# A change to a kernel

A Trainium2 kernel in raw Bass for eight cores. Each change is traced through the code before it is run; then its result is given, and at the end why.

## The inputs

From the reference program:

~~~python
D_MODEL = 1024
BATCH = 8
SEQ = 4096
DEPTH = 2
GRID_W = 64
CTX_LEN = 256
CHUNK = 128
A_HEADS = 4
A_HEAD_DIM = 128
A_W = A_HEADS * A_HEAD_DIM
B_GROUPS = 4
B_GROUP_DIM = 128
B_W = B_GROUPS * B_GROUP_DIM
AB_IN = 3 * A_W + 2 * B_W
AB_OUT = A_W + B_W
C_HEADS = 16
C_KV_HEADS = 4
C_GROUP = C_HEADS // C_KV_HEADS
C_HEAD_DIM = 64
C_Q_W = C_HEADS * C_HEAD_DIM
C_KV_W = C_KV_HEADS * C_HEAD_DIM
C_IN = 2 * C_Q_W + 2 * C_KV_W
WINDOW = 128
Q_BLOCK = 128
ROPE_BASE = 10000.0
NORM_EPS = 1e-6
NEG_INF = -1e30
N_EVEN = (DEPTH + 1) // 2
N_ODD = DEPTH // 2
def setup_inputs(seed: int = 0) -> dict:
    key = jax.random.key(seed)
    ks = jax.random.split(key, 16)
    def nrm(k, shape, s):
        return jax.random.normal(k, shape, jnp.float32) * s
    return {
        'x': nrm(ks[0], (BATCH, SEQ, D_MODEL), 1.0),
        'c': nrm(ks[1], (BATCH, D_MODEL), 1.0),
        'ctx': nrm(ks[2], (BATCH, CTX_LEN, D_MODEL), 1.0),
        'c_ctx': nrm(ks[3], (D_MODEL,), 1.0),
        'norm_g': 1.0 + nrm(ks[4], (DEPTH, D_MODEL), 0.02),
        'ada_w': nrm(ks[5], (DEPTH, D_MODEL, 3 * D_MODEL), 0.5 * D_MODEL ** -0.5),
        'ada_b': nrm(ks[6], (DEPTH, 3 * D_MODEL), 0.02),
        'w_in_ab': nrm(ks[7], (N_EVEN, D_MODEL, AB_IN), D_MODEL ** -0.5),
        'v_norm_g': 1.0 + nrm(ks[8], (N_EVEN, A_W), 0.02),
        'spatial_w': nrm(ks[9], (N_EVEN, A_HEADS, CHUNK, CHUNK), CHUNK ** -0.5),
        'spatial_b': 1.0 + nrm(ks[10], (N_EVEN, A_HEADS, CHUNK), 0.02),
        'w_out_ab': nrm(ks[11], (N_EVEN, AB_OUT, D_MODEL), AB_OUT ** -0.5),
        'w_in_c': nrm(ks[12], (N_ODD, D_MODEL, C_IN), D_MODEL ** -0.5),
        'sink_logit': nrm(ks[13], (N_ODD, C_HEADS), 0.5),
        'w_out_c': nrm(ks[14], (N_ODD, C_Q_W, D_MODEL), C_Q_W ** -0.5),
        'final_g': 1.0 + nrm(ks[15], (D_MODEL,), 0.02),
    }
~~~

## The kernel

This version passes the check below. Parts that the changes do not touch are left out, as marked.

~~~python
import numpy as np
import concourse.bass as bass
import concourse.mybir as mybir
from concourse.bass_utils import run_bass_kernel_spmd
F32 = mybir.dt.float32
BF16 = mybir.dt.bfloat16
AF = mybir.ActivationFunctionType
ALU = mybir.AluOpType
D = 1024
S = 4096
LC = 256
NT = S // 128
EPS = 1e-6
class Count:
# ... lines 15 to 26 left out
    def done(self, name, key):
        return self.step(name, key, 1)
    def landed(self, name, key, slot):
        return self.step(name + str(slot), key, 16)
    def at(self, name, key):
        where, value = self.known.get((name, key), (name, 1))
        return self.sem(where), value
# ... lines 34 to 39 left out
class Banks:
    def __init__(self, nc, known):
# ... lines 42 to 46 left out
        self.full = [nc.alloc_semaphore("full_%d" % i) for i in range(12)]
        self.free = [nc.alloc_semaphore("free_%d" % i) for i in range(12)]
        self.uses = [0] * 12
    def take(self, key, bank):
        n = self.uses[bank]
        self.uses[bank] = n + 1
        self.now[key] = (bank, n)
        return bank, n
    def of(self, key):
        return self.known.get(key, (0, 0))
    def filled(self, key):
        bank, n = self.of(key)
        return self.full[bank], n + 1
    def emptied(self, key):
        bank, n = self.of(key)
        return self.free[bank], n + 1
class Map:
    def __init__(self, nc, lo, size):
        self.nc, self.at, self.end = nc, lo, lo + size
    def t(self, name, shape, dt=F32):
        n = int(np.prod(shape[1:])) * (2 if dt == BF16 else 4)
        off = (self.at + 31) // 32 * 32
        assert off + n <= self.end, (name, off, n, self.end)
        self.at = off + n
        return self.nc.alloc_sbuf_tensor_at("s_" + name, list(shape), dt, offset=off)
    def sub(self, size):
        off = (self.at + 31) // 32 * 32
        assert off + size <= self.end, (off, size, self.end)
        self.at = off + size
        return Map(self.nc, off, size)
    def again(self):
        return Map(self.nc, self.at, self.end - self.at)
def ap(t, off, dims, p0=0, n=128):
    base = 0
    if type(t) is Bank:
        t, base = t.t, t.base
    row = int(np.prod(list(t.shape)[1:]))
    return bass.AP(t, p0 * row + base + off, [[row, n]] + [list(d) for d in dims])
PERM = np.array([p if p < 64 else 191 - p for p in range(128)])
def _tables():
    tb = {}
    tb["ident"] = np.eye(128, dtype=np.float32)
    r2 = np.arange(2)[:, None, None, None]
# ... lines 90 to 115 left out
    kk = np.arange(256)[None, :]
    be = 2 * np.pi * ((nn * kk) % 256) / 256.0
# ... lines 118 to 133 left out
def build(known):
    nc = bass.Bass("TRN2", target_bir_lowering=False)
    C = Count(nc, known[0])
    P = Banks(nc, known[1])
    def din(name, shape):
        return nc.dram_tensor(name, list(shape), F32, kind="ExternalInput")
# ... lines 140 to 150 left out
    d_xb = nc.dram_tensor("xb_scratch", [S, 512], BF16, kind="Internal")
    d_sgb = nc.dram_tensor("sgb_scratch", [128, 4, S], BF16, kind="Internal")
    d_yT = nc.dram_tensor("yT_scratch", [128, 8, S], BF16, kind="Internal")
    d_out = nc.dram_tensor("out", [S, D], F32, kind="ExternalOutput")
    lo = (nc.sbuf_base + 31) // 32 * 32
    M = Map(nc, lo, nc.sbuf_usable_end - lo)
    identF, identB, onesF = M.t("identF", [128, 128]), M.t("identB", [128, 128], BF16), M.t("onesF", [128, 128])
# ... lines 158 to 165 left out
    xd = [M.t("xd%d" % i, [128, D], BF16) for i in range(2)]
# ... lines 167 to 174 left out
    GT = [a.t("GT%d" % g, [128, 32, 128], BF16) for g in range(4)]
    syb = [a.t("syb0", [128, S], BF16)]
# ... lines 177 to 180 left out
    vhc = [a.t("vhc%d" % i, [128, 512], BF16) for i in range(2)]
# ... lines 182 to 194 left out
    winc = ek.again().t("winc", [128, 5, 8, 512], BF16)
# ... lines 196 to 198 left out
    st6 = [r.t("st6_%d" % i, [128, 12]) for i in range(2)]
    r0 = r.again()
    xt = [r.t("xt%d" % i, [128, D]) for i in range(4)]
    xn = [r.t("xn%d" % i, [128, D], BF16) for i in range(4)]
    stg = [r.t("stg%d" % i, [128, D]) for i in range(2)]
    r1 = r.again()
    hT = [r.t("hT%d" % i, [128, 8, 512], BF16) for i in range(2)]
    r2 = r.again()
# ... lines 207 to 210 left out
    ya = [r.t("ya%d" % i, [128, 512], BF16) for i in range(3)]
    sgo = [r.t("sgo%d" % i, [128, 512], BF16) for i in range(3)]
# ... lines 213 to 218 stand in the diff
    awst0 = [b.t("awst%d" % i, [128, 8, 256]) for i in range(4)]
    woutc = wo1
    b = r0.again()
    XR = [b.t("XR%d" % i, [128, 8, 512], BF16) for i in range(3)]
    XR.append(r1.again().t("XR3", [128, 8, 512], BF16))
    b = Map(nc, r1.at + 8192, p1_end - r1.at - 8192)
    TT = [b.t("TT%d" % i, [128, 32, 130], BF16) for i in range(2)]
    syb += [b.t("syb%d" % i, [128, S], BF16) for i in (1, 2)]
    b = r0.again()
# ... lines 228 to 239 stand in the diff
    on_t = [b.t("on0", [128, 256])]
    assert b.at <= r0.at
    b = wk.again()
    x1t = [b.t("x1t%d" % i, [128, D]) for i in range(6)]
    yTg = [b.t("yTg%d" % i, [128, 8, 256], BF16) for i in range(2)]
    t1 = [b.t("ra%d" % i, [128, 512]) for i in range(2)]
    t2 = [b.t("rb%d" % i, [128, 512]) for i in range(2)]
    b = Map(nc, r1.at, rk.end - r1.at)
# ... lines 248 to 280 stand in the diff
            extra += [("wt", k)] + ([("wlt", k + 2)] if k < 6 else [])
        extra += [("wcl", 0), ("wcl", 1)]
        for i in range(20):
            extra += [("wc", i)] + ([("wcl", i + 2)] if i < 18 else [])
        main = []
        for m in range(8):
            for j in range(4):
# ... lines 288 to 293 stand in the diff
            main.append(("mix", (m, 3)))
        first, rest = main[:24], main[24:]
        out = [("norm", t) for t in range(4)] + [("turn", (0, h)) for h in range(4)] + first
        done = 0
        for i, s_ in enumerate(rest):
            out.append(s_)
# ... lines 300 to 312 stand in the diff
    B_STEPS = (("QK", 0), ("QK", 1), ("PV", 0), ("QK", 2), ("PV", 1), ("QK", 3), ("PV", 2), ("PV", 3), ("ogT", 0),
               ("out", 0), ("fin", 0))
    def steps_3():
        at_a, at_b, out = {}, {}, []
        def a_next(t):
            i = at_a.get(t, 0)
            if 0 <= t < NT and i < len(A_STEPS):
                at_a[t] = i + 1
                out.append((A_STEPS[i], t))
# ... lines 322 to 337 left out
    S1, S2, SL = steps_1(), steps_2(), steps_3()
# ... lines 339 to 364 left out
    rope_n = {}
    for w, k in SL:
# ... lines 367 to 372 stand in the diff
        def take(key, banks=(0, 1, 2, 3, 4, 5), which=0):
            z, n = P.take(key, banks[ring[which] % len(banks)])
            ring[which] += 1
            return z, n
        def ada(l, cb):
            z, n = take(("ada", l, cb))
# ... lines 379 to 384 left out
            i.then_inc(P.full[z], 1)
        def modT_of(l, q, mod):
            z, n = take(("modT", l, q))
            e.wait_ge(*P.emptied(("ada", l, 7)))
# ... lines 389 to 392 left out
            i.then_inc(P.full[z], 1)
        def bcast(key, mod, p0, c0):
            z, n = take(key)
            e.wait_ge(*P.emptied(("ada", key[1], 11)))
            e.wait_ge(*C.at("ones", 0))
            e.wait_ge(P.free[z], n)
            e.matmul(out=P.f[z][:], lhsT=onesF[p0:p0 + 1, :], rhs=mod[p0:p0 + 1, c0:c0 + 512], start=True, stop=True
                     ).then_inc(P.full[z], 1)
# ... lines 401 to 415 left out
        def turn_pair(key, j_of, xs, ks, nt):
            z, n = take(key, (6, 7), 1)
            e.wait_ge(P.free[z], n)
            for i, k in enumerate(ks):
                for j, x_ in enumerate(xs):
                    o = i * nt + j * 128
                    last = e.transpose(out=P.b[z][:, o:o + 128], in_=x_[:, k * 128:(k + 1) * 128], identity=identB[:])
            last.then_inc(P.full[z], 1)
        e.wait_ge(*C.at("ident", 0))
        for cb in range(8):
# ... lines 426 to 435 left out
        for w, k in S1:
# ... lines 437 to 454 left out
            elif w in ("gb", "ga", "u"):
                m, c = k
                blk = {"gb": 4, "ga": 2, "u": 0}[w]
# ... lines 458 to 500 left out
            elif w == "cz":
# ... lines 502 to 508 left out
                i.then_inc(P.full[z], 1)
            elif w == "cf":
# ... lines 511 to 515 left out
                e.matmul(out=P.f[z][:, 0:256], lhsT=fc[:, 256:384], rhs=ZT[k][:, 256:512], start=False, stop=True
                         ).then_inc(P.full[z], 1)
            elif w == "co":
# ... lines 519 to 525 left out
                for kk in range(8):
                    i = e.matmul(out=P.f[z][:], lhsT=yTc[:, kk, j * 128:(j + 1) * 128], rhs=woutc[:, kk, cb * 512:(cb + 1) * 512],
                                 start=kk == 0, stop=kk == 7)
                i.then_inc(P.full[z], 1)
# ... lines 530 to 535 left out
        e.wait_ge(*C.at("tpad", 0))
        for w, (g, i) in S2:
# ... lines 538 to 543 stand in the diff
                        e.wait_ge(*P.emptied(("S1", g, jc)))
            else:
                e.wait_ge(*P.emptied(("M2", g, i)))
            e.wait_ge(P.free[z], n)
            if w == "S1":
                for jj in range(8):
                    for r2 in range(2):
                        r_ = slice(64 * r2, 64 * r2 + 64)
                        i_ = e.matmul(out=P.f[z][:, r2 * 512 + jj * 64:r2 * 512 + (jj + 1) * 64], lhsT=XR[i][r_, jj, g * 128:(g + 1) * 128],
                                      rhs=tab1[r_, i * 8 + jj, :], start=True, stop=True)
            elif w == "M2":
                for s in range(8):
                    i_ = e.matmul(out=P.f[z][:, s * 128:(s + 1) * 128], lhsT=GT[g][:, 8 * i + s, :], rhs=fc[:, 0:128], start=True, stop=True)
            else:
                for s in range(8):
# ... lines 559 to 563 left out
                    i_ = e.matmul(out=P.f[z][64:127, o:o + 128], lhsT=T_[:, sl, 2:65], rhs=tab2[:, t0 + 256:t0 + 384], start=False, stop=True)
            i_.then_inc(P.full[z], 1)
        for i in range(4):
# ... lines 567 to 597 stand in the diff
                    e.wait_ge(*C.at("yl", k))
                if k == 0:
                    e.wait_ge(*C.at("wsx", 7))
                for cb in range(2):
                    z, n = P.take(("op", k, cb), Z[n_z % 2])
                    n_z += 1
                    e.wait_ge(P.free[z], n)
                    for kk in range(8):
                        i = e.matmul(out=P.f[z][:], lhsT=yTg[k // 2 % 2][:, kk, k % 2 * 128:(k % 2 + 1) * 128],
                                     rhs=wout[:, kk, cb * 512:(cb + 1) * 512], start=kk == 0, stop=kk == 7)
                    i.then_inc(P.full[z], 1)
            elif w == "turn":
                z, n = P.take(("lhT", k), X[n_x % 2])
                n_x += 1
                e.wait_ge(*C.at("xnl", k))
# ... lines 613 to 615 left out
                i.then_inc(P.full[z], 1)
            elif w in ("q0", "q1", "kv", "g0", "g1"):
                if w == "q0":
                    e.wait_ge(*P.emptied(("lhT", k)))
                blk = {"q0": 0, "q1": 1, "kv": 2, "g0": 3, "g1": 4}[w]
# ... lines 621 to 625 left out
                i.then_inc(P.full[z], 1)
            elif w == "qk":
# ... lines 628 to 631 left out
                for h in range(16):
                    r0 = 64 * (h // 8)
                    i = e.transpose(out=P.b[z][r0:r0 + 64, (h % 8) * 128:(h % 8 + 1) * 128], in_=qr[k % 2][:, h * 64:(h + 1) * 64],
                                    identity=identB[:])
                i.then_inc(P.full[z], 1)
                z, n = P.take(("kT", k), X[n_x % 2])
# ... lines 638 to 640 left out
                for kh in range(4):
                    i = e.transpose(out=P.b[z][:, kh * 128:(kh + 1) * 128], in_=ap(krd[k % 2], kh * 128, [[1, 128]]), identity=identB[:])
                i.then_inc(P.full[z], 1)
            elif w == "QK":
                t, kh = k
                c4 = 4 * (kh % 2)
                if kh == 0:
                    e.wait_ge(*P.emptied(("qT", t)))
# ... lines 649 to 655 stand in the diff
                    e.wait_ge(P.free[z], n)
                    lhs = kcT[:, kh, idx, :] if kind == "c" else kTd[:, kh, idx, :]
                    e.matmul(out=P.f[z][:], lhsT=lhs, rhs=qT[t % 3][:, c4:c4 + 4, :], start=True, stop=True).then_inc(P.full[z], 1)
            elif w == "PV":
                t, kh = k
                bl = blocks(t)
                z, n = P.take(("pv", t, kh), 6)
# ... lines 663 to 676 left out
                i.then_inc(P.full[z], 1)
            elif w == "ogT":
# ... lines 679 to 685 left out
                i.then_inc(P.full[z], 1)
# ... lines 687 to 697 left out
    def act(e):
# ... lines 699 to 708 left out
        for w, k in S1:
# ... lines 710 to 735 left out
            elif w in ("gx", "gc"):
# ... lines 737 to 742 left out
                e.copy(out=dst[:, cb * 512:(cb + 1) * 512], in_=P.f[z][:]).then_inc(P.free[z], 1)
            elif w in ("cnorm", "cfin"):
# ... lines 745 to 751 left out
                e.activation(out=xd[k][:], in_=cxt[k][:], func=AF.Square, accum_out=ssc[k][:, 0:1]).then_inc(*C.done("sqc", (l, k)))
            elif w == "cxb":
                z, n = P.of((w, k))
                e.wait_ge(*P.filled((w, k)))
                e.copy(out=xbc[k][:], in_=P.f[z][:]).then_inc(P.free[z], 1)
            elif w == "cgb":
                silu((w, k), sgbc[k], 256)
            elif w == "cz":
                z, n = P.of((w, k))
                e.wait_ge(*P.filled((w, k)))
                e.copy(out=ZT[k][:], in_=P.f[z][:]).then_inc(P.free[z], 1)
        for w, (g, i) in S2:
            if w == "S1" and i < 3:
                z, n = P.of((w, g, i))
# ... lines 766 to 771 stand in the diff
                if g >= 2:
                    e.wait_ge(*P.filled(("S2", g - 2, i)))
                e.copy(out=ap(TT[g % 2], 8 * i * 130 + 2, [[130, 8], [1, 128]]), in_=ap(P.f[z], 0, [[128, 8], [1, 128]])
# ... lines 775 to 787 stand in the diff
                e.wait_ge(*P.filled(("kv", k)))
                if k >= 4:
                    e.wait_ge(*P.filled(("pv", k - 3, 3)))
                e.copy(out=ap(Vp, k % NR * 260, [[65, 4], [1, 64]]), in_=ap(P.f[z], 256, [[64, 4], [1, 64]])).then_inc(*C.done("V", k))
            elif w in ("g0", "g1"):
                gb = int(w[1])
                z, n = P.of((w, k))
# ... lines 795 to 799 left out
            elif w == "qk":
# ... lines 801 to 804 left out
                e.copy(out=ap(qT[k % 3], 0, [[1, 1024]]), in_=P.b[z][:]).then_inc(P.free[z], 1)
# ... lines 806 to 821 left out
    def dve(e):
# ... lines 823 to 830 left out
        def ada(l, cb, dst):
# ... lines 832 to 852 left out
        def turned(key, l, xc, dst, ks, nt):
            z, n = P.of(key)
            e.wait_ge(*C.at("mods", (l, xc)))
            e.wait_ge(*P.filled(key))
            for i, k in enumerate(ks):
                o = e.tensor_scalar(out=dst[:, k, 0:nt], in0=P.b[z][:, i * nt:(i + 1) * nt], scalar1=AB[l][:, xc, k:k + 1],
                                    scalar2=AB[l][:, xc, 8 + k:9 + k], op0=ALU.mult, op1=ALU.add)
            o.then_inc(P.free[z], 1)
        def stats(key, tag, s):
            z, n = P.of(key)
            e.wait_ge(*P.filled(key))
            e.bn_stats(out=s[:, 0:6], in_=P.f[z][:]).then_inc(*C.done("bn", tag))
            e.wait_ge(*C.at("bn", tag))
            e.bn_aggr(out=s[:, 6:8], in_=s[:, 0:6]).then_inc(*C.done("ba", tag))
        def centred(key, tag, s, dst):
            z, n = P.of(key)
            e.wait_ge(*C.at("ba", tag))
            e.wait_ge(*C.at("vrs", tag))
            e.tensor_scalar(out=dst[:], in0=P.f[z][:], scalar1=s[:, 6:7], scalar2=s[:, 9:10], op0=ALU.subtract, op1=ALU.mult
                            ).then_inc(P.free[z], 1)
        e.wait_ge(*C.at("ident", 0))
        e.tensor_copy(out=identB[:], in_=identF[:]).then_inc(*C.done("identB", 0))
        e.wait_ge(*C.at("sc", 0))
        scdup_of(0)
        for cb in range(8):
# ... lines 878 to 886 left out
        for w, k in S1:
# ... lines 888 to 957 left out
            elif w == "wo":
                e.wait_ge(*C.at("wsl", k))
                e.wait_ge(*P.emptied(("gc", 0, 1)))
                e.wait_ge(*C.at("tabs", "fc"))
                e.tensor_tensor(out=woutc[:, k, :], in0=stg[k % 2][:], in1=gc0[:], op=ALU.mult).then_inc(*C.done("woutc", k))
            elif w in ("cnorm", "cfin"):
                l = 0 if w == "cnorm" else 1
                e.wait_ge(*C.at("rstdc", (l, k)))
                e.tensor_scalar(out=xd[k][:], in0=cxt[k][:], scalar1=ssc[k][:, 3:4], scalar2=None, op0=ALU.mult
                                ).then_inc(*C.done("xnc", (l, k)))
# ... lines 968 to 975 stand in the diff
                e.wait_ge(*P.filled((w, k)))
                e.tensor_tensor(out=yTc[:, 4 + k, :], in0=P.f[z][:, 0:256], in1=sgbc[k][:], op=ALU.mult).then_inc(P.free[z], 1)
            elif w == "co":
                j, cb = k
                z, n = P.of((w,) + k)
# ... lines 981 to 983 left out
        for w, (g, i) in S2:
            if w == "S1" and i == 3:
                z, n = P.of((w, g, i))
# ... lines 987 to 992 stand in the diff
                if i == 0:
                    e.wait_ge(*C.at("sgl", g))
                e.wait_ge(*P.filled((w, g, i)))
                o = ap(s_, 8 * i, [[64, 64], [1, 8]])
                e.tensor_tensor(out=o, in0=ap(P.f[z], 0, [[1, 64], [128, 8]]), in1=o, op=ALU.mult)
                if i == 0:
                    o = ap(s_, 32, [[64, 64]])
                    e.tensor_tensor(out=o, in0=ap(P.f[z], 64, [[1, 64]]), in1=o, op=ALU.mult)
                f, ns = (1, 7) if i == 0 else (0, 8)
                o = ap(s_, 64 - 8 * i - f, [[64, 64], [-1, ns]])
                e.tensor_tensor(out=o, in0=ap(P.f[z], f * 128 + 64, [[1, 64], [128, ns]]), in1=o, op=ALU.mult).then_inc(P.free[z], 1)
        e.wait_ge(*C.at("consl", 4))
# ... lines 1005 to 1019 stand in the diff
        for w, k in SL:
            if w == "op":
                x_ = x1t[k % 6]
                e.wait_ge(*C.at("xl", ("r", k)))
                for cb in range(2):
                    z, n = P.of(("op", k, cb))
# ... lines 1026 to 1028 left out
            elif w == "norm":
# ... lines 1030 to 1032 left out
                e.scalar_tensor_tensor(out=junk[:], in0=x_[:], scalar=1.0, in1=x_[:], op0=ALU.mult, op1=ALU.mult,
# ... lines 1034 to 1037 left out
                e.scalar_tensor_tensor(out=xnl[k % 2][:], in0=x_[:], scalar=s[:, 3:4], in1=Arow1[:],
                                       op0=ALU.mult, op1=ALU.mult).then_inc(*C.done("xnl", k))
# ... lines 1040 to 1046 stand in the diff
                r = rope_n[w, k]
                nh = 4 if w == "kv" else 8
                z, n = P.of((w, k))
# ... lines 1050 to 1061 left out
            elif w in ("g0", "g1"):
                gb = int(w[1])
                z, n = P.of((w, k))
                s_ = sg1[k % 3][:, gb * 512:(gb + 1) * 512]
                e.wait_ge(*C.at("tanh", (gb, k)))
                e.scalar_tensor_tensor(out=s_, in0=s_, scalar=1.0, in1=P.f[z][:], op0=ALU.add, op1=ALU.mult).then_inc(P.free[z], 1)
            elif w == "qk":
                z, n = P.of(("kT", k))
                e.wait_ge(*P.filled(("kT", k)))
# ... lines 1071 to 1118 left out
    def pool(e):
# ... lines 1120 to 1125 left out
        def vrstd(tag, s):
            e.wait_ge(*C.at("ba", tag))
            e.tensor_scalar(out=s[:, 8:9], in0=s[:, 7:8], scalar1=EPS, scalar2=None, op0=ALU.add).then_inc(*C.done("vms", tag))
            e.wait_ge(*C.at("vms", tag))
            e.tensor_tensor(out=s[:, 9:10], in0=s[:, 8:9], in1=mhalf[:, 0:1], op=ALU.pow).then_inc(*C.done("vrs", tag))
# ... lines 1131 to 1133 left out
        for w, k in S1:
# ... lines 1135 to 1150 left out
                e.tensor_tensor(out=yTc[:, k, :], in0=svt[svt_of[w, k] % 2][:, 0:256], in1=usc[k % 2][:], op=ALU.mult
                                ).then_inc(*C.done("ym", (w, k)))
# ... lines 1153 to 1159 stand in the diff
                    e.tensor_copy(out=ap(tab1, 0, [[1, 2048]]), in_=ap(awst0[2], 0, [[1, 2048]])).then_inc(*C.done("tabs", k))
                elif k == "tabc":
# ... lines 1162 to 1165 left out
            elif w == "wo":
                e.wait_ge(*C.at("wsl", k))
                e.wait_ge(*P.emptied(("gx", 0, 1)))
                e.wait_ge(*P.filled(("ada", 0, 11)))
                e.tensor_tensor(out=wout[:, k, :], in0=stg[k % 2][:], in1=gx0[:], op=ALU.mult).then_inc(*C.done("wsx", k))
            elif w == "wt":
                e.wait_ge(*C.at("wsl", 8 + k))
                e.wait_ge(*P.emptied(("gx", 1, 1)))
                e.wait_ge(*P.filled(("co", 1, 1)))
                e.tensor_tensor(out=wo1[:, k, :], in0=stg[k % 2][:], in1=gx1[:], op=ALU.mult).then_inc(*C.done("wot", k))
            elif w == "wc":
# ... lines 1177 to 1183 stand in the diff
        e.wait_ge(*C.at("ym", ("mix", (7, 3))))
        for j in range(29, 32):
# ... lines 1186 to 1200 stand in the diff
            if w == "norm":
                rstd("rstd", ("l", k), ss[k % 4], "sqd")
            elif w in ("q0", "q1", "kv"):
                r = rope_n[w, k]
# ... lines 1205 to 1211 stand in the diff
                    last = ("qT", k - 2) if k >= 2 else None
                e.wait_ge(*P.emptied((w, k)))
                if last is not None:
                    e.wait_ge(*P.filled(last))
# ... lines 1216 to 1226 left out
            elif w == "PV":
                t, kh = k
                e.wait_ge(*P.emptied(("pv", t, kh)))
                if kh == 0:
                    e.wait_ge(*P.emptied(("g0", t)))
                    e.wait_ge(*P.emptied(("g1", t)))
# ... lines 1233 to 1238 left out
    def sp(e):
        def ada_load(l, cb, n):
            e.dma_start(out=ap(awst_[l][cb % n], 0, [[1, 2048]]), in_=d_ada_w.ap()[l, :, cb * 2048:(cb + 1) * 2048]
                        ).then_inc(*C.landed("aw", (l, cb), cb % n))
# ... lines 1243 to 1247 left out
        def win_load(i):
            blk, kh = WIN0[i]
# ... lines 1250 to 1258 left out
        e.dma_start(out=identF[:], in_=d_ident.ap()).then_inc(*C.landed("ident", 0, 0))
        for cb in range(4):
            ada_load(0, cb, 4)
        e.dma_start(out=ng[:], in_=d_ng.ap()).then_inc(*C.landed("consp", 0, 0))
        for t in range(4):
            x_load(t)
        e.dma_start(out=swf[:].rearrange("p (h q) -> p h q", h=4), in_=d_sw.ap().rearrange("h q p -> q h p")
                    ).then_inc(*C.landed("consp", 1, 0))
        e.dma_start(out=vgT[:], in_=d_vg.ap()).then_inc(*C.landed("consp", 2, 0))
        e.dma_start(out=sbB[:], in_=bass.AP(d_sb, 0, [[0, 128], [1, 512]])).then_inc(*C.landed("consp", 3, 0))
        for cb in range(4, 8):
            e.wait_ge(*P.filled(("ada", 0, cb - 4)))
# ... lines 1271 to 1273 left out
        for j in range(2):
            e.dma_start(out=cxt[j][:], in_=d_ctx.ap()[j * 128:(j + 1) * 128, :]).then_inc(*C.landed("cxl", j, j))
        for w, k in S1:
# ... lines 1277 to 1283 left out
            elif w == "xb":
                e.wait_ge(*P.emptied((w, k)))
                e.dma_start(out=d_xb.ap()[k * 128:(k + 1) * 128, :], in_=xbo[k % 3][:]).then_inc(*C.landed("stx", k, k % 3))
            elif w == "gb":
                i = 4 * k[0] + k[1]
                e.wait_ge(*P.emptied((w,) + k))
                e.dma_start(out=d_sgb.ap()[:, k[1], k[0] * 512:(k[0] + 1) * 512], in_=sgo[i % 3][:]).then_inc(*C.landed("sts", i, i % 3))
            elif w == "mix":
# ... lines 1292 to 1297 stand in the diff
                    e.dma_start(out=ap(awst0[2], 0, [[1, 2048]]), in_=d_tab1.ap()).then_inc(*C.landed("wl", k, 2))
                elif k == "tabc":
                    e.wait_ge(*C.at("wcasta", WIN0[8]))
                    e.dma_start(out=ap(awst0[0], 0, [[1, 1024]]), in_=d_tabc.ap()).then_inc(*C.landed("wl", k, 0))
                else:
                    e.wait_ge(*C.at("wcastd", WIN0[7]))
                    e.dma_start(out=ap(awst0[3], 0, [[1, 768]]), in_=d_tab2.ap()).then_inc(*C.landed("wl", "tabii", 3))
                    e.dma_start(out=ap(awst0[3], 768, [[1, 384]]), in_=d_fc.ap()).then_inc(*C.landed("wl", k, 3))
            elif w == "adal":
# ... lines 1307 to 1309 left out
                elif cb < 2:
                    e.wait_ge(*C.at("xnc", (1, 1)))
                else:
                    e.wait_ge(*P.filled(("ada", 1, cb - 2)))
                ada_load(l, cb, 4 if l == 0 else 2)
            elif w in ("wol", "wlt", "wcl"):
                i = k + {"wol": 0, "wlt": 8, "wcl": 16}[w]
                if 2 <= i < 10:
                    e.wait_ge(*C.at("wsx", i - 2))
                    e.wait_ge(*C.at("woutc", i - 2))
# ... lines 1320 to 1337 stand in the diff
        for c in range(4):
            e.wait_ge(*P.filled(("u", 7, c)))
        e.wait_ge(*P.emptied(("mix", 7, 3)))
        for g in range(3):
            e.dma_start(out=syb[g][:], in_=d_sgb.ap()[:, g, :]).then_inc(*C.landed("sgl", g, g))
        for jc in range(4):
            e.wait_ge(*P.filled(("S1", 3, jc)))
        e.wait_ge(*C.at("wca", 19))
        e.dma_start(out=cosT[:], in_=d_cos.ap()).then_inc(*C.landed("consl", 0, 0))
        e.dma_start(out=sinT[:], in_=d_sin.ap()).then_inc(*C.landed("consl", 1, 0))
        e.dma_start(out=maskf[:], in_=d_mask.ap()).then_inc(*C.landed("consl", 2, 0))
        e.dma_start(out=esink[:], in_=bass.AP(d_sink, 0, [[0, 128], [1, 16]])).then_inc(*C.landed("consl", 3, 0))
        e.dma_start(out=fg[:], in_=bass.AP(d_fg, 0, [[0, 128], [1, D]])).then_inc(*C.landed("consl", 4, 0))
# ... lines 1351 to 1361 stand in the diff
                    e.wait_ge(*C.at("stx", ("o", k - 6)))
                e.dma_start(out=x1t[k % 6][:], in_=d_x.ap()[k * 128:(k + 1) * 128, :]).then_inc(*C.landed("xl", ("r", k), k % 6))
# ... lines 1364 to 1369 stand in the diff
                e.wait_ge(*C.at("fin", t))
                e.dma_start(out=d_out.ap()[t * 128:(t + 1) * 128, :], in_=x1t[t % 6][:]).then_inc(*C.landed("stx", ("o", t), t % 6))
        for t in range(NT - 6, NT):
            e.wait_ge(*C.at("stx", ("o", t)))
# ... lines 1374 to 1384 left out
def host_inputs(inputs):
# ... lines 1386 to 1389 left out
    x, c, ctx, c_ctx = f(inputs["x"]), f(inputs["c"]), f(inputs["ctx"]), f(inputs["c_ctx"])
# ... lines 1391 to 1422 left out
~~~

## The check

Each version is built for the chip and then run in the instruction-level simulator with its race detector on. The run must end, and the outputs must be finite and agree with the reference within bounds. A version can fail by a data race, a semaphore race, a deadlock, NaN or inf, wrong values, a read of memory that it has not written, or a refusal by the build. The simulator fills memory that was never written with NaN and refuses most reads of bytes that still belong to an earlier tile.

## Change 1, to the kernel above

~~~diff
--- before.py
+++ after.py
@@ -213,6 +213,7 @@
     xbo = [r.t("xbo%d" % i, [128, 512], BF16) for i in range(3)]
     p1_end = r.at
     usc = [r.t("usc%d" % i, [128, 256]) for i in range(2)]
+    st6c = [r.t("st6c%d" % i, [128, 12]) for i in range(2)]
     b = r2.again()
     mod0, swf = b.t("mod0", [128, 2048]), b.t("swf", [128, 512])
     b = Map(nc, wo_at, 32768)
@@ -228,12 +229,14 @@
     cosT, sinT = b.t("cosT", [128, NT * 64]), b.t("sinT", [128, NT * 64])
     fg, esink, maskb = b.t("fg", [128, D]), b.t("esink", [128, 16]), b.t("maskb", [128, 256], BF16)
     maskf = b.again().t("maskf", [128, 256])
-    junk = b.t("junk", [128, D], BF16)
-    xnl = [b.t("xnl%d" % i, [128, D], BF16) for i in range(2)]
+    xnl = [b.t("xnl0", [128, D], BF16)]
+    b = Map(nc, r1.at - 8192, 8192)
+    hTd = b.again().t("hTd", [128, 8, 256], BF16)
     og = [b.t("og%d" % i, [128, D], BF16) for i in range(2)]
-    assert b.at <= r1.at
+    kcT = b.t("kcT", [128, 4, 2, 128], BF16)
     b = Map(nc, xd_at, 4096)
     krd = [b.t("krd%d" % i, [128, 4, 2, 64], BF16) for i in range(2)]
+    Vc = b.t("Vc", [128, 2, 4, 65], BF16)
     b = rk.again()
     ogT = [b.t("ogT%d" % i, [128, 8, 128], BF16) for i in range(2)]
     qr = [b.t("qr%d" % i, [128, D], BF16) for i in range(2)]
@@ -248,33 +251,32 @@
     NR = 4
     PT = [b.t("PT%d" % i, [128, 512], BF16) for i in range(12)]
     kTd, Vp = b.t("kTd", [128, 4, NR, 128], BF16), b.t("Vp", [128, NR, 4, 65], BF16)
-    kcT, Vc = b.t("kcT", [128, 4, 2, 128], BF16), b.t("Vc", [128, 2, 4, 65], BF16)
+    xnl.append(b.t("xnl1", [128, D], BF16))
     qT = [b.t("qT%d" % i, [128, 8, 128], BF16) for i in range(3)]
     sg1 = [b.t("sgl%d" % i, [128, D]) for i in range(3)]
-    hTl_at = (b.at + 31) // 32 * 32
     hT1 = [b.t("hTl%d" % i, [128, 8, 128], BF16) for i in range(2)]
-    on_t.append(b.t("on1", [128, 256]))
     den = [b.t("den%d" % i, [128, 8]) for i in range(2)]
-    hTd = Map(nc, hTl_at, 4096).t("hTd", [128, 8, 256], BF16)
+    junk = b.t("junk", [128, D], BF16)
+    on_t.append(Map(nc, r1.at - 1024, 1024).t("on1", [128, 256]))
     awst_, scd_, adab_ = (awst0, awst1), (scdup0, scdup1), (adab0, adab1)
     def steps_1():
         extra = [("tabl", "tabc"), ("tabl", "tabi"), ("tabl", "fc")] + [("adal", (0, cb)) for cb in (9,)]
         extra += [("tab", "tabc"), ("adal", (0, 8)), ("tab", "tabi"), ("adal", (0, 10)), ("tab", "fc"), ("adal", (0, 11))]
-        for cb in (8, 9, 10, 11):
-            extra += [("ada", (0, cb))]
-        extra += [("gx", (0, 0)), ("gx", (0, 1)), ("gc", (0, 0)), ("gc", (0, 1)), ("wol", 0), ("wol", 1)]
         ctx = [("cnorm", 0), ("cnorm", 1), ("cturn", 0), ("cturn", 1), ("cxb", 0), ("cxb", 1), ("cv", 0), ("cv", 1)]
         ctx += [("cgb", g) for g in range(4)]
         for h in range(4):
             ctx += [("cga", h), ("cu", h), ("cmix", h), ("cz", h)]
         ctx += [("cf", g) for g in range(4)]
+        extra += ctx[:12] + [("ada", (0, cb)) for cb in (8, 9, 10, 11)]
+        extra += [("gx", (0, 0)), ("gx", (0, 1)), ("gc", (0, 0)), ("gc", (0, 1)), ("wol", 0), ("wol", 1)]
+        ctx = ctx[12:]
         for k in range(8):
-            extra += ctx[4 * k:4 * k + 2] + [("wo", k)] + ctx[4 * k + 2:4 * k + 4] + ([("wol", k + 2)] if k < 6 else [])
+            extra += ctx[3 * k:3 * k + 1] + [("wo", k)] + ctx[3 * k + 1:3 * k + 3] + ([("wol", k + 2)] if k < 6 else [])
         for j in range(2):
             extra += [("co", (j, 0)), ("co", (j, 1)), ("cfin", j)]
         extra += [("adal", (1, 0)), ("adal", (1, 1))]
         for cb in range(12):
-            extra += [("ada", (1, cb))] + ([("adal", (1, cb + 2))] if cb < 10 else [])
+            extra += [("ada", (1, cb)), ("", 0)] + ([("adal", (1, cb + 2)), ("", 0)] if cb < 10 else [])
         extra += [("wlt", 0), ("wlt", 1), ("modT", (1, 0)), ("modT", (1, 1)), ("modT", (1, 2)), ("modT", (1, 3))]
         extra += [("gx", (1, 0)), ("gx", (1, 1)), ("ar", (1, 0)), ("ar", (1, 1))]
         for k in range(8):
@@ -288,6 +290,8 @@
                 main += [("xb", 4 * m + j)] + ([("norm", 4 * m + 4 + j)] if m < 7 else [])
             for j in range(4):
                 main += [("v", 4 * m + j), ("gb", (m, j))]
+            if m == 7:
+                main += [("xrl", jc) for jc in range(4)]
             for h in range(4):
                 main += [("ga", (m, h)), ("u", (m, h))] + ([("turn", (m + 1, h))] if m < 7 else [])
                 main += [("mix", (m, h - 1))] if h else []
@@ -300,13 +304,14 @@
             upto = (i + 1) * len(extra) // (len(rest) - 12)
             out += extra[done:upto]
             done = max(done, upto)
-        return out + extra[done:]
+        return [s_ for s_ in out + extra[done:] if s_[0] != ""]
     def steps_2():
         out = [("S1", (0, i)) for i in range(4)]
         for g in range(5):
             for i in range(4):
                 out += ([("S2", (g - 1, i))] if g > 0 else []) + ([("M2", (g, i))] if g < 4 else [])
                 out += [("S1", (g + 1, i))] if g < 3 else []
+                out += [(("dturn", (i, 0)) if i < 2 else ("dkv", (i - 2, 0)))] if g == 1 else [("dkT", (i, 0))] if g == 2 and i < 2 else []
         return out
     ORDER = "lbAbbAbbpAbbAbAaobAnb"
     A_STEPS = ("load", "op", "norm", "turn", "q0", "q1", "kv", "g0", "g1", "qk")
@@ -367,6 +372,7 @@
         if w in ("q0", "q1", "kv"):
             rope_n[w, k] = len(rope_n)
     rope_at = {v: k for k, v in rope_n.items()}
+    WIN1 = [(blk, q) for blk in (2, 0, 1, 3, 4) for q in range(4)]
     WIN0 = [(blk, kh) for blk in (3, 1, 4, 2, 0) for kh in range(2)]
     def pe(e):
         ring = [0, 0, 0]
@@ -538,6 +544,33 @@
             z, n = take((w, g, i), (8, 9, 10, 11), 2)
             if w == "S1":
                 e.wait_ge(*C.at("xrl", i))
+            elif w == "dturn":
+                e.wait_ge(*C.at("xnc", (1, 1)))
+                e.wait_ge(P.free[z], n)
+                for c in range(4):
+                    for j in range(2):
+                        o = c * 256 + j * 128
+                        i_ = e.transpose(out=P.b[z][:, o:o + 128], in_=xd[j][:, (4 * g + c) * 128:(4 * g + c + 1) * 128], identity=identB[:])
+                i_.then_inc(P.full[z], 1)
+                continue
+            elif w == "dkv":
+                if g == 0:
+                    e.wait_ge(*P.emptied(("dturn", 0, 0)))
+                    e.wait_ge(*P.emptied(("dturn", 1, 0)))
+                    e.wait_ge(*C.at("wca", 3))
+                e.wait_ge(P.free[z], n)
+                for kk in range(8):
+                    i_ = e.matmul(out=P.f[z][:, 0:512], lhsT=hTd[:, kk, g * 128:(g + 1) * 128], rhs=winc[:, 2, kk, :],
+                                  start=kk == 0, stop=kk == 7)
+                i_.then_inc(P.full[z], 1)
+                continue
+            elif w == "dkT":
+                e.wait_ge(*C.at("kd", g))
+                e.wait_ge(P.free[z], n)
+                for kh in range(4):
+                    i_ = e.transpose(out=P.b[z][:, kh * 128:(kh + 1) * 128], in_=ap(krd[g], kh * 128, [[1, 128]]), identity=identB[:])
+                i_.then_inc(P.full[z], 1)
+                continue
             elif w == "M2":
                 if i == 0:
                     for jc in range(4):
@@ -567,31 +600,7 @@
             e.wait_ge(*P.emptied(("S2", 3, i)))
         Z, X, SC = (0, 1), (5, 7), (2, 3, 4)
         n_z = n_x = n_s = 0
-        for i in range(2):
-            z, n = P.take(("dturn", i), X[i])
-            e.wait_ge(*C.at("xnc", (1, 1)))
-            e.wait_ge(P.free[z], n)
-            for c in range(4):
-                for j in range(2):
-                    o = c * 256 + j * 128
-                    i_ = e.transpose(out=P.b[z][:, o:o + 128], in_=xd[j][:, (4 * i + c) * 128:(4 * i + c + 1) * 128], identity=identB[:])
-            i_.then_inc(P.full[z], 1)
-        for j in range(2):
-            z, n = P.take(("dkv", j), Z[j])
-            if j == 0:
-                e.wait_ge(*P.emptied(("dturn", 0)))
-                e.wait_ge(*P.emptied(("dturn", 1)))
-                e.wait_ge(*C.at("wca", 19))
-            e.wait_ge(P.free[z], n)
-            for kk in range(8):
-                i_ = e.matmul(out=P.f[z][:], lhsT=hTd[:, kk, j * 128:(j + 1) * 128], rhs=winc[:, 2, kk, :], start=kk == 0, stop=kk == 7)
-            i_.then_inc(P.full[z], 1)
-            z, n = P.take(("dkT", j), X[j])
-            e.wait_ge(*C.at("kd", j))
-            e.wait_ge(P.free[z], n)
-            for kh in range(4):
-                i_ = e.transpose(out=P.b[z][:, kh * 128:(kh + 1) * 128], in_=ap(krd[j], kh * 128, [[1, 128]]), identity=identB[:])
-            i_.then_inc(P.full[z], 1)
+        e.wait_ge(*C.at("wca", 19))
         for w, k in SL:
             if w == "op":
                 if k % 2 == 0:
@@ -649,7 +658,8 @@
                     e.wait_ge(*P.emptied(("kT", min(t + 1, NT - 1))))
                     if t == 0:
                         for j in range(2):
-                            e.wait_ge(*P.emptied(("dkT", j)))
+                            e.wait_ge(*P.emptied(("dkT", j, 0)))
+                            e.wait_ge(*P.emptied(("dkv", j, 0)))
                 for bi, (kind, idx, mk) in enumerate(blocks(t)):
                     z, n = P.take(("s", t, kh, bi), SC[n_s % 3])
                     n_s += 1
@@ -766,6 +776,14 @@
                 e.wait_ge(*P.filled((w, g, i)))
                 e.copy(out=ap(GT[g], 8 * i, [[32, 2], [64, 64], [1, 8]]), in_=ap(P.f[z], 0, [[512, 2], [1, 64], [64, 8]])
                        ).then_inc(P.free[z], 1)
+            elif w == "dkv":
+                z, n = P.of((w, g, i))
+                e.wait_ge(*C.at("kd", g))
+                e.copy(out=ap(Vc, g * 260, [[65, 4], [1, 64]]), in_=ap(P.f[z], 256, [[64, 4], [1, 64]])).then_inc(P.free[z], 1)
+            elif w == "dkT":
+                z, n = P.of((w, g, i))
+                e.wait_ge(*P.filled((w, g, i)))
+                e.copy(out=ap(kcT, g * 128, [[256, 4], [1, 128]]), in_=ap(P.b[z], 0, [[128, 4], [1, 128]])).then_inc(P.free[z], 1)
             elif w == "M2":
                 z, n = P.of((w, g, i))
                 e.wait_ge(*P.filled((w, g, i)))
@@ -775,13 +793,6 @@
                        ).then_inc(P.free[z], 1)
         e.wait_ge(*C.at("consl", 4))
         e.activation(out=esink[:], in_=esink[:], func=AF.Exp).then_inc(*C.done("esx", 0))
-        for j in range(2):
-            z, n = P.of(("dkv", j))
-            e.wait_ge(*C.at("kd", j))
-            e.copy(out=ap(Vc, j * 260, [[65, 4], [1, 64]]), in_=ap(P.f[z], 256, [[64, 4], [1, 64]])).then_inc(P.free[z], 1)
-            z, n = P.of(("dkT", j))
-            e.wait_ge(*P.filled(("dkT", j)))
-            e.copy(out=ap(kcT, j * 128, [[256, 4], [1, 128]]), in_=ap(P.b[z], 0, [[128, 4], [1, 128]])).then_inc(P.free[z], 1)
         for w, k in SL:
             if w == "kv":
                 z, n = P.of(("kv", k))
@@ -968,8 +979,8 @@
             elif w == "cturn":
                 turned((w, k), 0, 1, hTc, range(4 * k, 4 * k + 4), 256)
             elif w == "cv":
-                stats((w, k), (w, k), st6[k % 2])
-                centred((w, k), (w, k), st6[k % 2], vhc[k])
+                stats((w, k), (w, k), st6c[k])
+                centred((w, k), (w, k), st6c[k], vhc[k])
             elif w == "cf":
                 z, n = P.of((w, k))
                 e.wait_ge(*P.emptied(("cgb", k)))
@@ -987,6 +998,16 @@
                 e.wait_ge(*P.filled((w, g, i)))
                 e.tensor_copy(out=ap(GT[g], 8 * i, [[32, 2], [64, 64], [1, 8]]), in_=ap(P.f[z], 0, [[512, 2], [1, 64], [64, 8]])
                               ).then_inc(P.free[z], 1)
+            elif w == "dturn":
+                if g == 0:
+                    e.wait_ge(*C.at("wca", 19))
+                turned((w, g, i), 1, 1, hTd, range(4 * g, 4 * g + 4), 256)
+            elif w == "dkv":
+                z, n = P.of((w, g, i))
+                e.wait_ge(*P.filled((w, g, i)))
+                e.wait_ge(*C.at("kone", 0))
+                e.tensor_copy(out=ap(krd[g], 0, [[320, 2], [128, 2], [1, 64]]), in_=ap(P.f[z], 0, [[128, 2], [64, 2], [1, 64]])
+                              ).then_inc(*C.done("kd", g))
             elif w == "S2":
                 z, n = P.of((w, g, i))
                 s_ = syb[g % 3]
@@ -1005,15 +1026,7 @@
         e.tensor_copy(out=maskb[:], in_=maskf[:]).then_inc(*C.done("maskc", 0))
         e.wait_ge(*C.at("esx", 0))
         e.tensor_scalar(out=esink[:], in0=esink[:], scalar1=2.0, scalar2=None, op0=ALU.mult).then_inc(*C.done("sink", 0))
-        e.wait_ge(*C.at("syl", 3))
-        for i in range(2):
-            turned(("dturn", i), 1, 1, hTd, range(4 * i, 4 * i + 4), 256)
-        for j in range(2):
-            z, n = P.of(("dkv", j))
-            e.wait_ge(*P.filled(("dkv", j)))
-            e.wait_ge(*C.at("vone", 0))
-            e.tensor_copy(out=ap(krd[j], 0, [[320, 2], [128, 2], [1, 64]]), in_=ap(P.f[z], 0, [[128, 2], [64, 2], [1, 64]])
-                          ).then_inc(*C.done("kd", j))
+        e.wait_ge(*C.at("syl", 4))
         e.wait_ge(*P.emptied(("ar", 1, 1)))
         e.wait_ge(*C.at("sink", 0))
         e.wait_ge(*C.at("maskc", 0))
@@ -1040,7 +1053,7 @@
             elif w == "turn":
                 z, n = P.of(("lhT", k))
                 e.wait_ge(*P.filled(("lhT", k)))
-                e.wait_ge(*(P.filled(("g1", k - 2)) if k >= 2 else P.filled(("dkv", 1))))
+                e.wait_ge(*(P.filled(("g1", k - 2)) if k >= 2 else P.filled(("dkv", 1, 0))))
                 e.tensor_tensor(out=ap(hT1[k % 2], 0, [[128, 8], [1, 128]]), in0=ap(P.b[z], 0, [[128, 8], [1, 128]]),
                                 in1=ap(AB[1], 8, [[1, 8], [0, 128]]), op=ALU.add).then_inc(P.free[z], 1)
             elif w in ("q0", "q1", "kv"):
@@ -1153,7 +1166,7 @@
             elif w in ("cnorm", "cfin"):
                 rstd("rstdc", (0 if w == "cnorm" else 1, k), ssc[k], "sqc")
             elif w == "cv":
-                vrstd((w, k), st6[k % 2])
+                vrstd((w, k), st6c[k])
             elif w == "tab":
                 e.wait_ge(*C.at("wl", k))
                 if k == "tabi":
@@ -1177,7 +1190,8 @@
                 e.wait_ge(*C.at("wsl", 16 + k))
                 if k == 0:
                     e.wait_ge(*P.filled(("ar", 1, 1)))
-                e.tensor_copy(out=ap(winc, k * 1024, [[1, 1024]]), in_=stg[k % 2][:]).then_inc(*C.done("wca", k))
+                blk, q = WIN1[k]
+                e.tensor_copy(out=ap(winc, blk * 4096 + q * 1024, [[1, 1024]]), in_=stg[k % 2][:]).then_inc(*C.done("wca", k))
         e.wait_ge(*P.emptied(("mix", 7, 3)))
         e.wait_ge(*C.at("sts", 31))
         e.wait_ge(*C.at("stx", 31))
@@ -1186,15 +1200,15 @@
             e.wait_ge(*C.at("sty", j))
         e.memset(ap(TT[0], 0, [[130, 32], [1, 2]]), 0.0)
         e.memset(ap(TT[1], 0, [[130, 32], [1, 2]]), 0.0).then_inc(*C.done("tpad", 0))
-        for i in range(4):
-            e.wait_ge(*P.filled(("S2", 3, i)))
-        e.wait_ge(*C.at("syl", 3))
-        e.wait_ge(*P.filled(("dturn", 1)))
-        e.memset(Vp[:], 1.0)
+        e.wait_ge(*P.filled(("dturn", 1, 0)))
         e.memset(Vc[:], 1.0)
         for kk in krd:
             i = e.memset(kk[:], 0.0)
-        i.then_inc(*C.done("vone", 0))
+        i.then_inc(*C.done("kone", 0))
+        for i in range(4):
+            e.wait_ge(*P.filled(("S2", 3, i)))
+        e.wait_ge(*C.at("syl", 4))
+        e.memset(Vp[:], 1.0).then_inc(*C.done("vone", 0))
         e.wait_ge(*C.at("vone", 0))
         e.wait_ge(*C.at("maskc", 0))
         for w, k in SL:
@@ -1205,7 +1219,7 @@
                 if w == "kv":
                     dims = [[128, 2], [64, 2], [1, 64]]
                     o_ = ap(krd[k % 2], 0, [[320, 2], [128, 2], [1, 64]])
-                    last = ("kT", k - 2) if k >= 2 else ("dkT", k)
+                    last = ("kT", k - 2) if k >= 2 else ("dkT", k, 0)
                 else:
                     dims = [[64, 8], [1, 64]]
                     o_ = ap(qr[k % 2], int(w[1]) * 512, dims)
@@ -1292,6 +1306,16 @@
                 i = 4 * k[0] + k[1]
                 e.wait_ge(*C.at("ym", (w, k)))
                 e.dma_start(out=d_yT.ap()[:, k[1], k[0] * 512:(k[0] + 1) * 512], in_=ya[i % 3][:]).then_inc(*C.landed("sty", i, i % 3))
+            elif w == "xrl":
+                if k == 0:
+                    for j in range(29, 32):
+                        e.wait_ge(*C.at("stx", j))
+                    e.wait_ge(*P.filled(("turn", 7, 3)))
+                if k == 3:
+                    e.wait_ge(*P.filled(("u", 6, 3)))
+                for r2 in range(2):
+                    e.dma_start(out=ap(XR[k], 0, [[1, 4096]], 64 * r2, 64),
+                                in_=bass.AP(d_xb, (32 * r2 + 8 * k) * 512, [[64 * 512, 64], [1, 4096]])).then_inc(*C.landed("xrl", k, k))
             elif w == "tabl":
                 if k == "tabi":
                     e.wait_ge(*C.at("wcasta", WIN0[6]))
@@ -1320,18 +1344,10 @@
                 elif i >= 10:
                     e.wait_ge(*(C.at("wot", i - 10) if i < 18 else C.at("wca", i - 18)))
                 src = (d_wout0, d_wout1, d_win1)[("wol", "wlt", "wcl").index(w)]
-                e.dma_start(out=stg[i % 2][:], in_=src.ap()[:, k * 1024:(k + 1) * 1024]).then_inc(*C.landed("wsl", i, i % 2))
+                o = k * 1024 if w != "wcl" else WIN1[k][0] * 4096 + WIN1[k][1] * 1024
+                e.dma_start(out=stg[i % 2][:], in_=src.ap()[:, o:o + 1024]).then_inc(*C.landed("wsl", i, i % 2))
                 if w == "wlt" and k == 0:
                     e.dma_start(out=Arow1[:], in_=bass.AP(d_ngrow, D, [[0, 128], [1, D]])).then_inc(*C.landed("gbl", 0, 0))
-        for j in range(29, 32):
-            e.wait_ge(*C.at("stx", j))
-        e.wait_ge(*P.filled(("turn", 7, 3)))
-        for jc in range(4):
-            if jc == 3:
-                e.wait_ge(*P.filled(("u", 6, 3)))
-            for r2 in range(2):
-                e.dma_start(out=ap(XR[jc], 0, [[1, 4096]], 64 * r2, 64),
-                            in_=bass.AP(d_xb, (32 * r2 + 8 * jc) * 512, [[64 * 512, 64], [1, 4096]])).then_inc(*C.landed("xrl", jc, jc))
         for j in range(29, 32):
             e.wait_ge(*C.at("sts", j))
             e.wait_ge(*C.at("sty", j))
@@ -1351,11 +1367,16 @@
         for g in range(4):
             for i in range(4):
                 e.wait_ge(*P.emptied(("S2", g, i)))
+            if g == 3:
+                e.wait_ge(*C.at("syl", 2))
+                e.dma_start(out=d_yT.ap()[:, 7, 0:512], in_=syb[0][:, 0:512]).then_inc(*C.landed("syl", 4, 1))
+                e.dma_start(out=d_yT.ap()[:, 7, 512:], in_=syb[0][:, 512:]).then_inc(*C.landed("syl", 3, 0))
+                continue
             e.dma_start(out=d_yT.ap()[:, 4 + g, :], in_=syb[g % 3][:]).then_inc(*C.landed("syl", g, 0))
             if g == 0:
                 e.wait_ge(*C.at("syl", 0))
                 e.dma_start(out=syb[0][:], in_=d_sgb.ap()[:, 3, :]).then_inc(*C.landed("sgl", 3, 0))
-        e.wait_ge(*C.at("syl", 3))
+        e.wait_ge(*C.at("syl", 4))
         for w, k in SL:
             if w == "load":
                 if k >= 6:
@@ -1364,6 +1385,8 @@
                 if k % 2 == 0:
                     if k >= 4:
                         e.wait_ge(*P.filled(("op", k - 3, 1)))
+                    if k == 4:
+                        e.wait_ge(*C.at("syl", 3))
                     e.dma_start(out=yTg[k // 2 % 2][:], in_=d_yT.ap()[:, :, k * 128:(k + 2) * 128]).then_inc(*C.landed("yl", k, k // 2 % 2))
             elif w == "fin":
                 t = k[0]
~~~

### Trace

1. The hunks, in order.
 - Layout: new `st6c`; `junk` moves to the `r1` region, `xnl1` joins it, and `hTd`, `og`, `kcT`, `on1` go into the 8192 bytes below `r1.at`. `Vc` joins `krd` at `xd_at`.
 - `steps_1`: twelve ctx steps move ahead of `ada` 8..11, `("",0)` pads appear and are filtered, and `xrl` becomes an S1 step at m=7.
 - `steps_2`: `dturn`, `dkv`, `dkT` enter S2 on ring 2, banks 8..11. `WIN1` reorders the winc loads.
 - PE, ACT, DVE, Pool: the context k/v work moves into S2; `kone` splits from `vone`.
 - SP: the last syb store is split into `syl` 4 (slot 1, columns 0..511) and `syl` 3 (slot 0, the rest). Three `syl` 3 waits become `syl` 4, and SP waits `syl` 3 at load k=4.

2. Space. r0 to r1 holds xt 16384 + xn 8192 + stg 8192 = 32768. The lower part is cosT and sinT 16384, fg 4096, esink 64, maskb 512, xnl0 2048 = 23104, under 24576. The upper 8192 is `stg`: og 4096, kcT to 6144, on1 at 7168..8191. In the r1 region, kcT 2048, Vc 1040 and on1 1024 leave, while xnl1 2048 and junk 2048 arrive: 4112 out, 4096 in. xd_at: krd 2048 + Vc 1040 = 3088 of 4096. All of these fit.

3. Is `hTd` written while `stg0` is still live? DVE does `e.wait_ge(*C.at("wca", 19))` before the first `dturn`, and wca 19 is the last read of stg. `kcT` in stg1 is written by ACT after `dkT` is filled, which follows `kd` and so that same wait. XR0..2 end at r0+24576, exactly where hTd starts. Closed.

4. Is `xd` overwritten too early by `krd` and `Vc`? Pool waits `P.filled(("dturn", 1, 0))`, the last PE reader of xd, then does the memsets. DVE `dkv` waits `kone`, and ACT's Vc copy waits `kd`. Phase 3's krd write for k=0,1 waits `("dkT", k, 0)` filled. Closed.

5. Order and deadlock in S2. For g=1 the items are dturn 0, dturn 1, dkv 0, dkv 1; for g=2, dkT 0 and dkT 1. PE dkv 0 waits both dturn emptied, which needs DVE and wca 19, and Pool finished `wc` before `tpad`. Pool's `kone` needs dturn filled only. ACT waits at dkv for `kd`, and no earlier step on DVE or PE needs a later ACT step. Each bank gets one free increment per use: DVE `turned`, the ACT Vc copy (after DVE's read through `kd`), and the ACT kcT copy. No cycle appears.

6. ACT's phase-3 `V` copy lost its indirect `vone` order: can it precede the Vp memset? The copy waits kv filled; PE's q0 waits lhT emptied; that needs PE's `turn`, which waits `xnl`; DVE's xnl write uses the Pool rstd in `s[:,3:4]`. Pool reaches rstd only after `e.wait_ge(*C.at("vone", 0))`. The rstd wait itself is in a left-out DVE line, unchanged. The path holds.

7. `xrl` earlier. At k=0 SP waits stx 29..31, covering all three slots, and turn (7,3) filled, the last reader of xn. XR3 lies on hT[0], whose last reader is m=6, and k=3 waits `("u", 6, 3)`. Everything waited for precedes it in S1. Closed.

8. `steps_1` slices: 32 ctx steps, 12 moved, 20 left. `3*k` slices cover 0..19 by k=6; k=7 adds only wo 7. wo still follows gx and gc. WIN1 offsets: blk*4096 + q*1024 matches winc's [5,8,512] row, and blk 2 is wca 0..3. PE waits wca 3 for dkv and wca 19 before SL. `st6c` has separate writers and readers per k. Closed.

9. The semaphore counts of `syl`. Slot 0: g=0,1,2 reach 48, SP waits `syl` 2 before issuing the next, so `syl` 3 is 64 and no other increment can fake it. Slot 1: `syl` 4 is 16. The Trainium skill's DMA page says that only the full increment means the data has landed, and that two DMAs sharing one semaphore can fake an intermediate count; the wait for 48 needs all three. No semaphore race.

10. DRAM side of the split. yTg for k=0 and k=2 reads columns 0..511, covered by `syl` 4; k=4 waits `syl` 3. The DRAM bytes are ordered.

11. SBUF side: what reuses `syb[0]` while the store of columns 512..4095 still reads it? Formerly DVE, Pool and SP all waited `syl` 3 before phase 3. Now only SP does, at k=4. syb[1] and syb[2] are covered, since `syl` 4 is issued after the wait on `syl` 2. syb[0] is not.

12. Where syb[0] lies. It follows GT in `a`: GT is 4*8192 = 32768, so syb0 is bytes 32768..40959 of `a`. The `wk.again()` layout is x1t 6*4096 = 24576, yTg 8192 to 32768, t1 4096 to 36864, t2 4096 to 40960. Both total 40960, the size of five 8*512 bf16 weight blocks, and SP loads syb only after u (7,c) is filled, the last use of the first weights. The definitions of `a` and `wk` are left out; the matching sizes point to one region. There t1 and t2 fall exactly on syb0, with t1[0] on bytes 0..2047.

13. Trip k=0: `syl` 3 reads syb0 bytes 1024..8191 per partition. DVE waits `syl` 4, then runs norm 0, turn 0 and rope q0 0, whose scratch is t1 and t2 (the rope body is left out). Its inputs follow yl 0, op 0 and lhT 0. SP issues yl 0 before its `syl` 3 wait, so nothing on that path carries `syl` 3. The skill's DMA page also says a later DMA landing does not order an earlier one. At k=4 and later the order could arrive through yl 4, but trips 0..3 write t1 and t2 first. If the regions coincide, the read and the writes are unordered.

14. Weighing. Steps 3 to 10 close. The one open place is the weakened wait on `syl` 3: the DMA read of syb[0] against the first rope writes of t1/t2. It rests on an inferred aliasing, supported by equal byte totals. The forecast is a data race on those bytes; should the regions be separate, a pass is expected.

Verdict before the run: it fails with a data race (chance of passing: 40 in 100).

### Result

The version passed the check. It also gave the right result on a Trainium2 chip.

## Why change 1 passed

A near version failed with a semaphore race:

~~~text
SemaphoreRace: SP (I-736) waits for semaphore $171 syl0 >= 48, which can be met by SP (I-724) (incremented it to 32), SP (I-729) (incremented it to 48) and also by SP (I-729) (incremented it to 48), SP (I-735) (incremented it to 64): on hardware the wait may pass after either.
~~~

From that version to this one:

~~~diff
--- before.py
+++ after.py
@@ -234,7 +234,8 @@
     hTd = b.again().t("hTd", [128, 8, 256], BF16)
     og = [b.t("og%d" % i, [128, D], BF16) for i in range(2)]
-    kcT, Vc = b.t("kcT", [128, 4, 2, 128], BF16), b.t("Vc", [128, 2, 4, 65], BF16)
+    kcT = b.t("kcT", [128, 4, 2, 128], BF16)
     b = Map(nc, xd_at, 4096)
     krd = [b.t("krd%d" % i, [128, 4, 2, 64], BF16) for i in range(2)]
+    Vc = b.t("Vc", [128, 2, 4, 65], BF16)
     b = rk.again()
     ogT = [b.t("ogT%d" % i, [128, 8, 128], BF16) for i in range(2)]
@@ -659,4 +660,5 @@
                         for j in range(2):
                             e.wait_ge(*P.emptied(("dkT", j, 0)))
+                            e.wait_ge(*P.emptied(("dkv", j, 0)))
                 for bi, (kind, idx, mk) in enumerate(blocks(t)):
                     z, n = P.take(("s", t, kh, bi), SC[n_s % 3])
@@ -1367,4 +1369,5 @@
                 e.wait_ge(*P.emptied(("S2", g, i)))
             if g == 3:
+                e.wait_ge(*C.at("syl", 2))
                 e.dma_start(out=d_yT.ap()[:, 7, 0:512], in_=syb[0][:, 0:512]).then_inc(*C.landed("syl", 4, 1))
                 e.dma_start(out=d_yT.ap()[:, 7, 512:], in_=syb[0][:, 512:]).then_inc(*C.landed("syl", 3, 0))
@@ -1374,5 +1377,4 @@
                 e.wait_ge(*C.at("syl", 0))
                 e.dma_start(out=syb[0][:], in_=d_sgb.ap()[:, 3, :]).then_inc(*C.landed("sgl", 3, 0))
-        e.wait_ge(*C.at("syl", 2))
         e.wait_ge(*C.at("syl", 4))
         for w, k in SL:
~~~

The change holds at the split store of `syb[0]`: its second half is the fourth store on `syl0`, and its first half alone is on `syl1`.

`e.wait_ge(*C.at("syl", 2))` now stands before either half of the last store is issued. Only the stores of g = 0, 1 and 2 can then raise `syl0`, so 48 needs all three. In the near version this wait stood after `syl` 3 was issued on slot 0. The message names exactly that: `syl0 >= 48` can be met by I-724 and I-729, which bring it to 48, or by I-729 and I-735, the last of which takes the count to 64. The deciding rule, from the message, is that a wait may not be reachable through different increments. The Trainium skill's DMA page gives the chip reason: one in-flight DMA's early engine increments can fill another's count.

After the wait, `syl` 4 alone is on slot 1, and `syl` 3 can only be the 64. Columns 512 and up are first loaded at k = 4, behind `e.wait_ge(*C.at("syl", 3))`.

The remaining risk is a write over `syb[0]` while `syl` 3 reads it. If rope scratch shares those bytes, its first writes follow yl 0, issued later by SP over the same 128 partitions. By the DMA page, a later descriptor's completion guarantees that an earlier one on the same queue of the same DMA engine has finished reading. Likely this is the order that holds.

The trace in hindsight. Steps 11 and 13 went wrong: step 11 calls `syb[0]` uncovered, and step 13 argues it. Step 13 states that "nothing on that path carries `syl` 3" and that the DMA page says "a later DMA landing does not order an earlier one". That is half of the page's rule: within one queue of one DMA engine, the earlier one may not have finished writing, but it has finished reading. The suspected hazard was an overwrite of the source, `in_=syb[0][:, 512:]`, which needs only the reads to be over. SP issues that store before `out=yTg[k // 2 % 2][:]` for k = 0. Both have 128 partitions as the slowest dimension, so each runs on 16 engines, and the rope scratch is written only after that load has landed.

Step 12 also carried the forecast on an inferred overlap; no run shows whether the regions coincide. Step 9 was right: the place of the `syl` 2 wait keeps the count unambiguous, and the near version's failure lies there.

To carry over. When a wait on a DMA store is weakened, ask separately whether its destination must have landed or its source merely been read, since by the DMA page a later descriptor's completion on the same queue of the same DMA engine guarantees the second only. When stores share a semaphore, check that each intermediate wait precedes the next store's issue, or that the next store's increments are ordered after those the wait counts.
